# A change to a kernel

A Trainium2 kernel in raw Bass. Each change is traced through the code before it is run; then its result is given, and at the end why.

## The inputs

From the reference program:

~~~python
D_MODEL = 1024
BATCH = 1
SEQ = 256
DEPTH = 2
N_HEADS = 16
HEAD_DIM = D_MODEL // N_HEADS
D_FF = 4 * D_MODEL
N_A_LAYERS = DEPTH // 2
N_B_LAYERS = DEPTH - N_A_LAYERS
MOBA_BLOCK = 256
MOBA_TOPK = 3
MOBA_Q_CHUNK = 16
FOX_Q_BLOCK = 128
RMS_EPS = 1e-6
NEG_INF = -1e30
DEPTH_2 = 1
EXPAND = 2
D_MIX = EXPAND * D_MODEL
D_SSD = D_MIX // 2
D_MLA = D_MIX - D_SSD
SSD_HEAD_DIM = 64
SSD_HEADS = D_SSD // SSD_HEAD_DIM
SSD_GROUPS = 2
SSD_HPG = SSD_HEADS // SSD_GROUPS
SSD_STATE = 128
CONV_WIDTH = 4
CHUNK = 128
MLA_HEADS = 8
QK_NOPE = 64
QK_ROPE = 32
QK_DIM = QK_NOPE + QK_ROPE
V_HEAD = D_MLA // MLA_HEADS
Q_LORA = 384
KV_LORA = 256
ROPE_THETA = 10000.0
Q_BLOCK = 128
D_FF_2 = 2816
N_MOD = 9
EPS = 1e-6
D_CONV = D_SSD + 2 * SSD_GROUPS * SSD_STATE
IN_WIDTHS = (D_SSD, D_SSD, SSD_GROUPS * SSD_STATE, SSD_GROUPS * SSD_STATE,
             SSD_HEADS, Q_LORA, KV_LORA, QK_ROPE)
D_IN_PROJ = sum(IN_WIDTHS)
IN_SPLITS = tuple(int(v) for v in np.cumsum(IN_WIDTHS)[:-1])
def setup_inputs(seed=0):
    out = dict(first_inputs(seed))
    for name, value in second_inputs(seed + 1).items():
        if name != "x":
            out[name + "_2"] = value
    return out
def setup_inputs(seed=0):
    import zlib
    import numpy as np
    out = dict(_drawn_inputs(seed))
    spreads = {}
    factors = {'attn_norm': 8.0,
     'kv_norm': 8.0,
     'mlp_norm': 3.275,
     'final_norm': 2.708,
     'conv_b_2': 7.442,
     'd_skip_2': 7.442,
     'ssd_norm_w_2': 3.302,
     'q_norm_w_2': 8.0,
     'kv_norm_w_2': 3.142,
     'mla_norm_w_2': 3.257,
     'norm_ffn2_2': 3.438}
    for name, (base, spread) in spreads.items():
        noise = np.random.default_rng([zlib.crc32(name.encode()), seed]).standard_normal(out[name].shape)
        drawn = base * np.exp(spread * noise) if base else spread * noise
        out[name] = __import__('jax').numpy.asarray(drawn.astype(out[name].dtype))
    for name, factor in factors.items():
        out[name] = (out[name] * factor).astype(out[name].dtype)
    return out
~~~

## The kernel

This version passes the check below. Parts that the changes do not touch are left out, as marked.

~~~python
from contextlib import ExitStack
import numpy as np
import concourse.bass as bass
from concourse import mybir
ALU = mybir.AluOpType
ACT = mybir.ActivationFunctionType
AX_X = mybir.AxisListType.X
F32 = mybir.dt.float32
F32R = mybir.dt.float32r
I32 = mybir.dt.int32
U32 = mybir.dt.uint32
P = 128
S = 256
TT = S // P
D = 1024
CT = D // P
H = 16
DH = D // H
F1 = 4096
F2 = 2816
HM = 8
# ... lines 22 to 24 left out
VH = 128
# ... lines 26 to 29 left out
SEG = S + P
# ... lines 31 to 37 left out
U_V = 3
# ... lines 39 to 42 left out
WOVEN = 10
# ... lines 44 to 53 left out
U_Z = U_TAIL + 14
U_OUT = U_Z + 4
U_FFN2 = U_OUT + 8
# ... lines 57 to 63 left out
STAGES = ["attn0", "o0", "mlp0", "kv", "q", "o1", "mlp1", "ffn1", "mix", "lat", "mla", "ssd", "ffn2"]
PAIRS = {s: 3 if s == "lat" else 4 for s in STAGES}
PAIR0 = {s: sum(PAIRS[r] for r in STAGES[:i]) for i, s in enumerate(STAGES)}
TR_STAGES = [s for s in STAGES if s not in ("q", "o0", "o1")]
TR0 = {s: sum(PAIRS[r] for r in TR_STAGES[:i]) for i, s in enumerate(TR_STAGES)}
TR0["q"] = TR0["kv"]
# ... lines 70 to 75 stand in the diff
          ("c_2", 8), ("conv_b_2", 12)]
ROWS_B = [("b_ada_2", 72), ("conv_w_2", 48)]
COL_A = {n: sum(k for _, k in ROWS_A[:i]) for i, (n, _) in enumerate(ROWS_A)}
COL_B = {n: sum(k for _, k in ROWS_B[:i]) for i, (n, _) in enumerate(ROWS_B)}
NA = sum(k for _, k in ROWS_A)
# ... lines 81 to 85 left out
def build(nc, t_in, out):
    g = t_in
    with ExitStack() as ctx:
# ... lines 89 to 96 left out
        xn = sb("xn", [P, TT, D])
# ... lines 98 to 103 left out
        work = sb("work", [P, 6 * SEG])
        stage = sb("stage", [P, 11264])
        gB = sb("gB", [P, D])
# ... lines 107 to 121 left out
        sums = sb("sums", [P, 8])
# ... lines 123 to 126 left out
        rs = sb("rs", [P, TT, H])
        rinv = sb("rinv", [P, TT, H])
# ... lines 129 to 135 left out
        ps = ctx.enter_context(nc.psum_tensor("ps", [P, 8, 512], F32))
# ... lines 137 to 153 left out
        xs = st[:, 4096:6144].rearrange("p (t n) -> p t n", t=TT)
# ... lines 155 to 161 left out
        mix_diag = st[:, 10240:11264].rearrange("p (c n) -> p c n", c=CT)
        sq_scratch = st[:, 9216:10240].rearrange("p (t n) -> p t n", t=TT)
# ... lines 164 to 219 left out
        exped = sem("exped")
        p_tr = sem("p_tr")
        p_copied = sem("p_copied")
        pv_done = sem("pv_done")
        o_ready = sem("o_ready")
# ... lines 225 to 236 left out
        gate_done = sem("gate_done")
# ... lines 238 to 284 left out
        y_done = sem("y_done")
        y_ready = sem("y_ready")
        ssd_sq = sem("ssd_sq")
        mla_sq = sem("mla_sq")
# ... lines 289 to 308 left out
        def bank(b, n=512):
            return ps[:, b, 0:n]
        def banks(b, n):
            return ps[:].rearrange("p b n -> p (b n)")[:, 512 * b:512 * b + n]
# ... lines 313 to 336 left out
        def _(sp):
            for t in range(TT):
                sp.dma_start(x[:, t], g["x"][0, t * P:(t + 1) * P, :]).then_inc(x_landed, 16)
            def load(n, s, src, land=None):
# ... lines 341 to 343 left out
                sp.dma_start(w_view(raw, s, kn, w), src).then_inc(w_landed[s], 16)
# ... lines 345 to 415 left out
            for t in range(TT):
                for v in range(2):
                    cols = slice(512 * v, 512 * v + 512)
                    sp.wait_ge(out_ready, 2 * t + v + 1)
                    sp.dma_start(out[0, t * P:(t + 1) * P, cols], x[:, t, cols]).then_inc(stored, 16)
            sp.wait_ge(stored, 32 * TT)
        @block.gpsimd
        def _(pool):
            G = nc.gpsimd
            n = [0]
            def link(ins):
                n[0] += 1
                ins.then_inc(pstep, 1)
                pool.wait_ge(pstep, n[0])
# ... lines 430 to 463 left out
            pool.wait_ge(pv_done, H)
# ... lines 465 to 467 left out
            pool.wait_ge(pv_done, 2 * H)
            fetch_part(ADA0, ADA1)
        @block.scalar
        def _(act):
# ... lines 472 to 488 left out
            def splits(upto):
                while done[0] <= upto:
                    split(done[0], slot(done[0]), unit_size(done[0]))
                    done[0] += 1
            def square(j):
                for t in range(TT):
# ... lines 495 to 498 left out
                    A.activation(xn[:, t], x[:, t], ACT.Square, accum_out=sums[:, t:t + 1]).then_inc(sq_done, 1)
            def gained(stage_name, dst, gain, shift=None, npairs=4, bank_of=TBANK, ntiles=CT, first=0):
                for j in range(first, npairs):
# ... lines 502 to 505 left out
                    for q in range(n):
                        c = 2 * j + q
                        src = ps[:, bank_of[j], q * S:(q + 1) * S]
                        if shift is None:
                            ins = A.activation(dst[:, c], src, ACT.Copy, scale=gain(c))
                        else:
                            ins = A.activation(dst[:, c], src, ACT.Identity, scale=gain(c), bias=shift(c))
                    ins.then_inc(in_hi, 1)
            def scale_rows(idx):
                act.wait_ge(r_ready, idx + 1)
                A.activation(xn[:, 1], x[:, 1], ACT.Copy, scale=newt[:, 2, 1:2]).then_inc(xn1_done, 1)
            def gate_copy(k, factor):
                act.wait_ge(gate_ps, k + 1)
                A.activation(gB[:], banks(0, D), ACT.Copy, scale=factor).then_inc(gate_done, 1)
            def part_squares(b, t):
                for v in range(2):
                    cols = slice(512 * v, 512 * v + 512)
                    act.wait_ge(x_part, 4 * b + 2 * t + v + 1)
                    ins = A.activation(fscr[:, 2 * t + v] if b == 0 else xn[:, t, cols], x[:, t, cols], ACT.Square, scale=D ** -0.5,
                                       accum_out=sums[:, 2 * t + v:2 * t + v + 1])
                if b == 0:
                    for v in range(2):
                        act.wait_ge(xg_part, 2 * t + v + 1)
                        ins = A.activation(fscr[:, 4 + 2 * t + v], xn[:, t, 512 * v:512 * v + 512], ACT.Square, scale=D ** -0.5,
                                           accum_out=sums[:, 4 + 2 * t + v:5 + 2 * t + v])
                ins.then_inc(sq_part, 1)
            def part_norm(b, ahead):
                for t in range(TT):
# ... lines 534 to 537 left out
                    cols = slice(512 * t, D)
                    A.activation(xn[:, t, cols], (xn if b == 0 else x)[:, t, cols], ACT.Copy,
                                 scale=newt[:, 2, t:t + 1]).then_inc(xn_act, 1)
            def plain(h0, j, dst):
                act.wait_ge(pv_done, h0 + 4 * (j + 1))
                A.activation(dst.rearrange("p c n -> p (c n)"), bank(4 + j % 2), ACT.Copy).then_inc(in_hi, 1)
            def head_exp(hg, h, src, scale):
                act.wait_ge(maxed, hg + 1)
                if h >= 2:
                    act.wait_ge(p_tr, hg - 1)
                b = h % 2
                A.activation(pb[:, b, 0:P], src(b)[:, 0:P], ACT.Exp, bias=nmx[:, b, 0:1], scale=scale,
                             accum_out=rs[:, 0, h:h + 1])
                A.activation(pb[:, b, P:SEG], src(b)[:, P:SEG], ACT.Exp, bias=nmx[:, b, 1:2], scale=scale,
                             accum_out=rs[:, 1, h:h + 1]).then_inc(exped, 1)
            def p_copy(hg, h):
                act.wait_ge(p_tr, hg + 1)
                if h >= 2:
                    act.wait_ge(pv_done, hg - 1)
                A.activation(pt[:, h % 2], bank(2 + h % 2, SEG), ACT.Copy).then_inc(p_copied, 1)
            def mla_heads(h0, scale):
                for h in range(HM):
                    head_exp(h0 + h, h, lambda b: bank(b, SEG), scale)
                    if h == 1:
# ... lines 562 to 569 stand in the diff
                if u >= 2:
                    act.wait_ge(conv_out, u - 1)
                for q in range(2):
                    c = 2 * u + q
                    ins = A.activation(conv_buf(u)[:, q], ps[:, X_BANK[u], q * S:(q + 1) * S], ACT.Identity,
# ... lines 575 to 580 left out
            def kv_copy(half):
                act.wait_ge(w_used, U_KV[half] + 1)
                src = banks(0, 768).rearrange("p (h n) -> p h n", h=4)
                A.activation(ktok[:, 0].rearrange("p (h n) -> p h n", h=HM)[:, 4 * half:4 * half + 4, 0:NOPE],
                             src[:, :, 0:NOPE], ACT.Copy)
                A.activation(vm[:, 0].rearrange("p (h n) -> p h n", h=HM)[:, 4 * half:4 * half + 4],
                             src[:, :, NOPE:192], ACT.Copy).then_inc(mq_tok, 1)
            def block_heads(n0, h0, att):
                def p_exp(h):
                    head_exp(h0 + h, h, lambda b: bank(b, SEG), DH ** -0.5)
                splits(n0 + U_V + 5)
                p_exp(0)
                p_exp(1)
                tok_copy(att, 4, vt[:, 0])
                for h in range(H):
                    p_copy(h0 + h, h)
                    if h % 2 == 0 and h < WOVEN:
# ... lines 598 to 607 stand in the diff
                act.wait_ge(r_ready, idx + 1)
                A.activation(dst, banks(b0, dst.shape[1]), ACT.Copy, scale=newt[:, 2, 0:1]).then_inc(tok_copied, 1)
            def chunk(cs, used_units, b, silu, buf):
                cs1 = cs + 1
                act.wait_ge(w_used, used_units)
# ... lines 613 to 615 left out
                if silu:
                    A.activation(hr, bank(b), ACT.Silu).then_inc(gated, 1)
                    act.wait_ge(h_sq, cs1)
                    A.activation(hh[:, buf].rearrange("p c n -> p (c n)"), hs, ACT.Copy).then_inc(h_hi, 1)
                else:
                    A.activation(hr, bank(b), ACT.Relu).then_inc(gated, 1)
                    act.wait_ge(gated, cs1)
                    A.activation(hh[:, buf].rearrange("p c n -> p (c n)"), hr, ACT.Square).then_inc(h_hi, 1)
            def mlp(n0, c0):
                def body(i):
                    for j in range(MLP_BODY):
                        chunk(i * MLP_BODY + (c0 + j), up_end(n0, i, j, 2, MLP_BODY), 4 + j, False, j)
# ... lines 628 to 634 left out
                chunk(c0 + CH1 - 1, n0 + 2 * (CH1 - 1), 4, False, 0)
            def swiglu(n0, c0):
                def body(i):
                    for j in range(FFN_BODY):
# ... lines 639 to 642 left out
                        chunk(i * FFN_BODY + (c0 + j), used, 4 + 2 * j, True, j)
# ... lines 644 to 654 left out
                chunk(c0 + CH2 - 1, n0 + 3 * (CH2 - 1) + 1, 4, True, 0)
            col = lambda tab, cols, name, off=0: (lambda c: tab[:, cols[name] + off + c:cols[name] + off + c + 1])
            def load_rows(tbl, names, row0):
                for name, k in names:
                    v = g[name]
                    src = {1: lambda: v.rearrange("(r n) -> r n", n=P),
# ... lines 661 to 663 left out
                    act.dma_start(rows[row0[name]:row0[name] + k, tbl, :], src).then_inc(landed_, 16)
# ... lines 665 to 721 left out
            A.activation(tail[:, 0], banks(0, TAILW), ACT.Copy).then_inc(tail_act, 1)
            act.wait_ge(tail_act, 1)
            act.wait_ge(tail_dve, 1)
            for t in range(TT):
                A.activation(xn[:, t, 0:QL], tail[:, t, CQ0:CQ0 + QL], ACT.Square, accum_out=sums[:, t:t + 1])
                ins = A.activation(xn[:, t, QL:QL + KVL], tail[:, t, CKV0:CKV0 + KVL], ACT.Square,
                                   accum_out=sums[:, 2 + t:3 + t])
# ... lines 729 to 747 left out
            A.activation(qtok[:, 0], banks(0, 768), ACT.Copy).then_inc(mq_tok, 1)
# ... lines 749 to 764 left out
            A.activation(xs[:, 0], banks(0, D), ACT.Copy).then_inc(xs_tok, 1)
            conv_silu(5)
            splits(U_Z + 3)
            act.wait_ge(w_used, U_Z + 2)
            A.activation(z[:, :, 0:512], ps[:, 6:8], ACT.Silu).then_inc(z_done, 1)
            act.wait_ge(mqk_T, 2)
            for b in range(4):
                ins = A.activation(qTm[0:QK, 2 * b:2 * b + 2], ps[0:QK, b].rearrange("p (h n) -> p h n", h=2), ACT.Copy)
# ... lines 773 to 785 stand in the diff
            act.wait_ge(r_ready, 3)
            A.activation(xn[:, 1], xn[:, 1], ACT.Copy, scale=newt[:, 2, 1:2]).then_inc(mla_act, 1)
            act.wait_ge(ac_done, 1)
            for h in range(H):
                act.wait_ge(row_ps, h + 1)
                if h >= 2:
                    act.wait_ge(dec_m, h - 1)
                b = h % 2
                A.activation(tb[:, b, 0:S], bank(b, S), ACT.Exp, bias=nac[:, 0, h:h + 1])
# ... lines 795 to 800 stand in the diff
                act.wait_ge(y_ready, t + 1)
                for gr in range(2):
                    ins = A.activation(xn[:, t, 512 * gr:512 * gr + 512], xs[:, t, 512 * gr:512 * gr + 512],
                                       ACT.Square, accum_out=sums[:, 2 * t + gr:2 * t + gr + 1])
                ins.then_inc(ssd_sq, 1)
            splits(U_OUT + 4)
# ... lines 807 to 810 left out
            gate_copy(2, 0.5)
# ... lines 812 to 815 left out
        def _(dve):
# ... lines 817 to 819 left out
            def link(ins):
                n[0] += 1
                ins.then_inc(dstep, 1)
                dve.wait_ge(dstep, n[0])
# ... lines 824 to 830 left out
            def splits(upto):
                while done[0] <= upto:
                    split(done[0], slot(done[0]), unit_size(done[0]))
                    done[0] += 1
            norms = [0]
            def rstd(cols, width, ready=None):
                m, guess, y, p = (newt[:, k, 0:cols] for k in range(4))
                link(V.tensor_scalar(m, sums[:, 0:cols], 1.0 / width, EPS, ALU.mult, ALU.add))
                link(V.tensor_scalar(guess.bitcast(U32), m.bitcast(U32), 1, None, ALU.logical_shift_right))
                link(V.tensor_scalar(y.bitcast(I32), guess.bitcast(I32), -1.0, float(0x5F3759DF), ALU.mult, ALU.add))
                for step in range(3):
                    link(V.scalar_tensor_tensor(p, y, -0.5, m, ALU.mult, ALU.mult))
                    link(V.tensor_tensor(p, p, y, ALU.mult))
                    ins = V.scalar_tensor_tensor(y, p, 1.5, y, ALU.add, ALU.mult)
# ... lines 845 to 860 left out
            def norm(j):
                dve.wait_ge(sq_done, 2 * j + 2)
                r = rstd(2, D, r_ready)
                V.tensor_scalar(xn[:, 0], x[:, 0], r[:, 0:1], None, ALU.mult).then_inc(xn_done, 1)
            def flat(a):
                return a.rearrange("p c n -> p (c n)")
            def gained(stage_name, hi, lo, gain, shift=None, npairs=4, bank_of=TBANK, ntiles=CT, first=0):
                for j in range(first, npairs):
                    dve.wait_ge(in_hi, PAIR0[stage_name] + j + 1)
                    for q in range(min(2, ntiles - 2 * j)):
                        c = 2 * j + q
                        src = ps[:, bank_of[j], q * S:(q + 1) * S]
                        if shift is None:
                            ins = V.scalar_tensor_tensor(lo[:, c], src, gain(c), hi[:, c].bitcast(F32),
                                                         ALU.mult, ALU.subtract)
                        else:
                            if j >= 2 and q == 0:
                                dve.wait_ge(in_ready, PAIR0[stage_name] + j - 1)
                            ins = V.tensor_scalar(tmp2[:, j % 2, q * S:(q + 1) * S], src, gain(c), shift(c),
                                                  ALU.mult, ALU.add)
                    if shift is not None:
                        link(ins)
                        ins = V.tensor_tensor(flat(lo[:, 2 * j:2 * j + 2]), tmp2[:, j % 2],
                                              flat(hi[:, 2 * j:2 * j + 2]).bitcast(F32), ALU.subtract)
                    ins.then_inc(in_ready, 1)
            def plain(stage_name, j, hi, lo):
                dve.wait_ge(in_hi, PAIR0[stage_name] + j + 1)
                V.tensor_tensor(flat(lo), bank(4 + j % 2), flat(hi).bitcast(F32), ALU.subtract).then_inc(in_ready, 1)
            def qk_copy(n0, m):
                dve.wait_ge(w_used, n0 + QK_POS[m] + 1)
                dst, quad = (qx if m % 2 else kx), m // 2
                for odd, heads_ in ((0, even_heads), (1, odd_heads)):
                    r = rB[DH * odd:DH * odd + DH].unsqueeze(1).to_broadcast([DH, 2, S])
                    ins = V.tensor_tensor(heads_(dst, quad), qk_half(m, odd), r, ALU.mult)
                ins.then_inc(qk_copied, 1)
            def tok_copy(idx, b0, dst):
                dve.wait_ge(w_used, TOK_END[idx])
                V.tensor_scalar(dst, banks(b0 + 2, dst.shape[1]), newt[:, 2, 1:2], None, ALU.mult).then_inc(tok_copied2, 1)
            def head_max(hg, h, src, scale):
                b = h % 2
                V.reduce_max(mx[:, b, 0:1], src[:, 0:P], AX_X)
                link(V.reduce_max(mx[:, b, 1:2], src[:, P:SEG], AX_X))
# ... lines 903 to 918 stand in the diff
                def p_max(h):
                    dve.wait_ge(scored, h0 + h + 1)
                    head_max(h0 + h, h, bank(h % 2, SEG), scale)
                def normalise(h):
                    dve.wait_ge(exped, h0 + h + 1)
                    link(V.reciprocal(rinv[:, :, h:h + 1], rs[:, :, h:h + 1]))
                    w = pb[:, h % 2]
                    V.tensor_scalar(w[:, 0:P], w[:, 0:P], rinv[:, 0, h:h + 1], None, ALU.mult)
                    V.tensor_scalar(w[:, P:SEG], w[:, P:SEG], rinv[:, 1, h:h + 1], None,
                                    ALU.mult).then_inc(p_normed, 1)
                splits(n0 + U_V + 5)
                p_max(0)
                p_max(1)
# ... lines 932 to 951 stand in the diff
                    dve.wait_ge(scored, h0 + h + 1)
                    head_max(h0 + h, h, bank(h % 2, SEG), scale)
                    if h == 1:
                        splits(U_OUT + 1)
                        dve.wait_ge(w_used, U_Z + 4)
# ... lines 957 to 967 stand in the diff
                    for q in range(2):
                        acc = conv_buf(u)[:, q, k:S]
                        ins = V.scalar_tensor_tensor(acc, ps[:, X_BANK[u], q * S:(q + 1) * S - k], conv_w(3 - k, 2 * u + q),
                                                     acc, ALU.mult, ALU.add)
# ... lines 972 to 979 left out
            def residual(idx):
                for t in range(TT):
                    residual_wait(idx, t)
                    for v, done_ in ((0, x_half), (1, x_ready)):
                        xv = x[:, t, v * 512:v * 512 + 512]
                        V.tensor_tensor(xv, xv, bank(2 * t + v), ALU.add).then_inc(done_, 1)
            def scaled_residual_halves(idx, k):
                for t in range(TT):
                    residual_wait(idx, t)
                    for v, done_ in ((0, x_half), (1, x_ready)):
                        xv = x[:, t, v * 512:v * 512 + 512]
                        V.scalar_tensor_tensor(xv, bank(2 * t + v), rsq[:, k, t:t + 1], xv,
                                               ALU.mult, ALU.add).then_inc(done_, 1)
            def rsqrt(t, parts):
# ... lines 994 to 998 left out
                link(V.tensor_scalar(z.bitcast(I32), guess.bitcast(I32), -1.0, float(0x5F3759DF), ALU.mult, ALU.add))
                V.tensor_scalar(q2, m, 0.0625, None, ALU.mult)
                link(V.tensor_scalar(w, z, z, m, ALU.mult, ALU.mult))
                link(V.scalar_tensor_tensor(z, w, -3.0, z, ALU.add, ALU.mult))
                link(V.tensor_scalar(w, z, z, q1, ALU.mult, ALU.mult))
                link(V.scalar_tensor_tensor(z, w, -3.0, z, ALU.add, ALU.mult))
                V.tensor_scalar(guess, z, -0.125, None, ALU.mult)
                link(V.tensor_scalar(w, z, z, q2, ALU.mult, ALU.mult))
                return V.scalar_tensor_tensor(y, w, -3.0, guess, ALU.add, ALU.mult)
            def part_rstd(b, t):
                def mean(m):
                    a0, a1 = (sums[:, 2 * t + v:2 * t + v + 1] for v in range(2))
                    if b == 0:
                        g0, g1 = (sums[:, 4 + 2 * t + v:5 + 2 * t + v] for v in range(2))
                        e = newt[:, 1, 2 + t:3 + t]
                        V.tensor_scalar(e, a0, a1, EPS, ALU.add, ALU.mult)
                        link(V.tensor_scalar(m, g0, g1, EPS * EPS, ALU.add, ALU.add))
                        link(V.tensor_scalar(m, m, e, None, ALU.add))
                    else:
                        link(V.tensor_scalar(m, a0, a1, EPS, ALU.add, ALU.add))
# ... lines 1019 to 1024 left out
            def gained_parts(idx, k):
                for t in range(TT):
                    residual_wait(idx, t)
                    for v in range(2):
                        xv = x[:, t, v * 512:v * 512 + 512]
                        V.scalar_tensor_tensor(xv, bank(2 * t + v), rsq[:, k, t:t + 1], xv,
                                               ALU.mult, ALU.add).then_inc(x_part, 1)
                    dve.wait_ge(nb_landed, 16)
                    for v in range(2):
                        cols = slice(v * 512, v * 512 + 512)
                        dve.wait_ge(x_part, 2 * t + v + 1)
                        V.tensor_tensor(xn[:, t, cols], x[:, t, cols], nB[:, cols], ALU.mult).then_inc(xg_part, 1)
# ... lines 1037 to 1072 left out
            def gated_part(idx, b, t):
                residual_wait(idx, t)
                n0 = n[0]
                for v in range(2):
                    cols = slice(v * 512, v * 512 + 512)
                    n[0] += 1
                    V.tensor_tensor(xn[:, t, cols], gB[:, cols], bank(2 * t + v), ALU.mult).then_inc(dstep, 1)
                for v in range(2):
                    cols = slice(v * 512, v * 512 + 512)
                    dve.wait_ge(dstep, n0 + v + 1)
                    V.tensor_tensor(x[:, t, cols], x[:, t, cols], xn[:, t, cols], ALU.add).then_inc(x_part, 1)
# ... lines 1084 to 1088 left out
            def chunk(cs, b, silu, buf):
# ... lines 1090 to 1092 left out
                if silu:
                    V.tensor_tensor(hs, hr, bank(b + 1), ALU.mult).then_inc(h_sq, 1)
# ... lines 1095 to 1099 left out
            def mlp(n0, c0, b0, nb):
                def body(i, with_ada=True):
                    k = 0
                    for j in range(MLP_BODY):
                        chunk(i * MLP_BODY + (c0 + j), 4 + j, False, j)
                        for q in range(2):
                            u = n0 + 2 * j + 2 + q
                            split(u + 2 * MLP_BODY * i if isinstance(i, int) else (u, i), slot(u))
                            for _ in range((2, 1, 1)[j] if q else (0, 2, 2)[j]):
                                if with_ada:
                                    ada_add(i + b0, k)
# ... lines 1111 to 1117 left out
                chunk(c0 + CH1 - 1, 4, False, 0)
                ada_out(b0, nb)
            def swiglu(n0, c0):
                def body(i):
                    for j in range(FFN_BODY):
# ... lines 1123 to 1125 left out
                        chunk(i * FFN_BODY + (c0 + j), 4 + 2 * j, True, j)
# ... lines 1127 to 1137 left out
                chunk(c0 + CH2 - 1, 4, True, 0)
            def ada_add(b, c):
# ... lines 1140 to 1145 left out
                else:
                    dve.wait_ge(a_sum, b * CT + c)
                    V.scalar_tensor_tensor(aacc, v, cact[:, c:c + 1], aacc, ALU.mult, ALU.add).then_inc(a_sum, 1)
            def ada_out(b0, count):
                w0 = COL_B["b_ada_2"] + CT * b0
                dve.wait_ge(a_red, b0 + count)
                V.tensor_tensor(modT[:].rearrange("p k n -> p (k n)")[:, CT * b0:CT * (b0 + count)],
                                     ps[:, 7, CT * b0:CT * (b0 + count)], vB[:, w0:w0 + CT * count], ALU.add).then_inc(a_out, 1)
                dve.wait_ge(a_out, 1 if b0 == 0 else 2)
            def modulation(k, normw):
                w0 = COL_A[normw]
                V.scalar_tensor_tensor(mgain[:, k], modT[:, k, CT:2 * CT], 1.0, vA[:, w0:w0 + CT],
                                       ALU.add, ALU.mult).then_inc(mod_done, 1)
            def gate_diag(k, dst=diag):
                V.tensor_tensor(dst, ident[:].unsqueeze(1).to_broadcast([P, CT, P]),
                                modT[:, k, 2 * CT:3 * CT].unsqueeze(2).to_broadcast([P, CT, P]),
                                ALU.mult).then_inc(diag_done, 1)
            def gate_copy(k, b0, factor):
                dve.wait_ge(gate_ps, k + 1)
                V.tensor_scalar(gB[:], banks(b0, D), factor, None, ALU.mult).then_inc(gate_done, 1)
            def log1p(k):
                dve.wait_ge(sp_exp, k)
                V.tensor_scalar(sm[:, 3], sm[:, 2], 1.0, None, ALU.add).then_inc(sp_one, 1)
                dve.wait_ge(sp_one, k)
                link(V.scalar_tensor_tensor(sm[:, 1], sm[:, 3], -1.0, sm[:, 2], ALU.add, ALU.subtract))
                link(V.reciprocal(sm[:, 6], sm[:, 3]))
                link(V.tensor_tensor(sm[:, 1], sm[:, 1], sm[:, 6], ALU.mult))
                dve.wait_ge(sp_ln, k)
# ... lines 1174 to 1183 left out
            V.tensor_copy(vA[:, 0:na], bank(1, na)).then_inc(vecs, 1)
# ... lines 1185 to 1192 left out
            qk_copy(U_ATT0, 0)
# ... lines 1194 to 1198 left out
            qk_copy(U_ATT0, 1)
            splits(4)
            qk_copy(U_ATT0, 2)
# ... lines 1202 to 1204 left out
            V.tensor_tensor(selr[:], ident[:, 0:H], ident[:, 32:32 + H], ALU.add).then_inc(sel_done, 1)
# ... lines 1206 to 1251 left out
            dve.wait_ge(gate_done, 1)
# ... lines 1253 to 1257 left out
            V.tensor_copy(tail[:, 1], banks(2, TAILW)).then_inc(tail_dve, 1)
# ... lines 1259 to 1272 left out
            V.tensor_scalar(sm[:, 3], sm[:, 2], 1.0, None, ALU.add).then_inc(sp_one, 1)
# ... lines 1274 to 1281 left out
            V.tensor_copy(qtok[:, 1], banks(2, 768)).then_inc(mq_tok2, 1)
# ... lines 1283 to 1300 left out
            def kv_copy(half):
                dve.wait_ge(w_used, U_KV[half] + 1)
                src = banks(2, 768).rearrange("p (h n) -> p h n", h=4)
                V.tensor_copy(kt4[:, 1, 4 * half:4 * half + 4, 0:NOPE], src[:, :, 0:NOPE])
                V.tensor_copy(vm[:, 1].rearrange("p (h n) -> p h n", h=HM)[:, 4 * half:4 * half + 4],
                              src[:, :, NOPE:192]).then_inc(mq_tok2, 1)
# ... lines 1307 to 1313 left out
            link(V.scalar_tensor_tensor(sm[:, 1], sm[:, 3], -1.0, sm[:, 2], ALU.add, ALU.subtract))
            link(V.reciprocal(sm[:, 6], sm[:, 3]))
# ... lines 1316 to 1318 left out
            link(V.scalar_tensor_tensor(sm[:, 5], sm[:, 0], 0.0, sm[:, 4], ALU.max, ALU.add))
            dve.wait_ge(al_exp, 1)
            V.scalar_tensor_tensor(by_t(sm[:, 6]), by_t(sm[:, 5]), -1.0,
                                   aexp[:].unsqueeze(1).to_broadcast([P, TT, H]), ALU.mult, ALU.mult).then_inc(ssd_in, 1)
# ... lines 1323 to 1325 left out
            for k, (u, w) in enumerate(((u1, 1), (u2, 0), (u2, 1), (u1, 0))):
                ins = V.tensor_tensor(r4[k], u, sc[:, w], ALU.mult)
            link(ins)
            for t in range(TT):
                wide = [a[:, t:t + 1].to_broadcast([P, HM, 16]) for a in r4]
                V.tensor_tensor(kt4[:, t, :, NOPE:NOPE + 16], wide[0], wide[1], ALU.subtract)
                ins = V.tensor_tensor(kt4[:, t, :, NOPE + 16:QK], wide[2], wide[3], ALU.add)
# ... lines 1333 to 1337 left out
            V.tensor_copy(xs[:, 1], banks(2, D)).then_inc(xs_tok2, 1)
# ... lines 1339 to 1348 left out
            for t in range(TT):
                ins = V.tensor_tensor(by_head(xdt[:, t]), by_head(xs[:, t]),
                                      by_t(sm[:, 5])[:, t].unsqueeze(2).to_broadcast([P, H, DH]), ALU.mult)
            ins.then_inc(xdt_done, 1)
            dve.wait_ge(xdt_done, 1)
            for t in range(TT):
                ins = V.tensor_tensor(by_head(xs[:, t]), by_head(xs[:, t]),
                                hb[:, 3].unsqueeze(2).to_broadcast([P, H, DH]), ALU.mult)
            link(ins)
            splits(U_OUT)
            mla_heads(2 * H, QK ** -0.5)
            dve.wait_ge(cb_ps, 1)
            for gr in range(2):
                V.tensor_copy(cb[:, gr], bank(gr, SEG))
            V.tensor_scalar(sm[:, 7], bank(2, TT * H), -1.0, None, ALU.mult).then_inc(ac_done, 1)
            V.tensor_copy(rowf[0:H, 0:S], ps[0:H, 3, 0:S])
# ... lines 1365 to 1370 stand in the diff
            gate_copy(1, 6, 1.0)
            def add_half(t, v):
                cols = slice(512 * v, 512 * v + 512)
                link(V.tensor_tensor(xs[:, t, cols], xs[:, t, cols], bank(6 - 2 * v + t), ALU.add))
                return V.tensor_tensor(xs[:, t, cols], xs[:, t, cols], z[:, t, cols], ALU.mult)
            for h in range(H):
                dve.wait_ge(dec_exp, h + 1)
                if h >= 2:
                    dve.wait_ge(y_done, h - 1)
                V.tensor_tensor(pb[:, h % 2], tb[:, h % 2], cb[:, h // CT], ALU.mult).then_inc(dec_m, 1)
                if 1 <= h <= 4:
                    gained("mla", bh, bl, gcol("mla_norm_w_2"), first=h - 1, npairs=h, bank_of=MLA_BANK)
                if h in (10, 12):
# ... lines 1384 to 1389 stand in the diff
                add_half(t, 1).then_inc(y_ready, 1)
            dve.wait_ge(ssd_sq, 2)
            r = rstd(4, 512)
            for t in range(TT):
                for gr in range(2):
                    half = xs[:, t, 512 * gr:512 * gr + 512]
                    ins = V.tensor_scalar(half, half, r[:, 2 * t + gr:2 * t + gr + 1], None, ALU.mult)
                ins.then_inc(y_ready, 1)
            splits(U_OUT + 4)
# ... lines 1399 to 1405 left out
            dve.wait_ge(gate_done, 3)
            dve.wait_ge(nb_landed, 32)
            for t in range(TT):
                gated_part(6, PART["out"], t)
                part_rstd(PART["out"], t)
                for v in range(2):
                    cols = slice(v * 512, v * 512 + 512)
                    V.scalar_tensor_tensor(x[:, t, cols], x[:, t, cols], newt[:, 2, t:t + 1], nB[:, cols],
                                           ALU.mult, ALU.mult).then_inc(out_ready, 1)
        @block.tensor
        def _(pe):
# ... lines 1417 to 1492 left out
            def d_units(n0, count, b0, xh, xl, stage_name=None, width=D, start=True):
                for u in range(count):
                    d_unit(n0 + u, slot(n0 + u), b0, 2, width, xh, xl, 2 * u, start and u == 0, u == count - 1,
                           stage_name)
            def transposes(src, ready, bank_of=TBANK, ntiles=CT, before=None):
                for t in range(TT):
                    if isinstance(ready[t], tuple):
                        pe.wait_ge(*ready[t])
                    for c in range(ntiles):
# ... lines 1502 to 1506 left out
                        ins = T.transpose(o, src[:, t, c * P:(c + 1) * P], ident[:])
# ... lines 1508 to 1516 left out
            def part_T(b):
                pe.wait_ge(xn_act, 2 * b + 1)
                for _ in range(3):
                    for c in range(CT):
                        T.transpose(ps[:, TBANK[c // 2], (c % 2) * S:(c % 2) * S + P], xn[:, 0, c * P:(c + 1) * P],
                                    ident[:])
                transposes(xn, [(xn_act, 2 * b + 1), {0: (xn_dve, b + 1), 4: (xn_act, 2 * b + 2)}])
            def mla_heads(h0):
                def weights_T(h):
                    pe.wait_ge(exped, h0 + h + 1)
                    if h >= 2:
                        pe.wait_ge(p_copied, h0 + h - 1)
# ... lines 1529 to 1531 left out
                def values(h):
                    pe.wait_ge(p_copied, h0 + h + 1)
                    half, hc = divmod(h, HM // 2)
                    if h == 0:
                        pe.wait_ge(z_done, 1)
                    elif hc == 0:
                        pe.wait_ge(z_raw, 1)
                    cols = slice(hc * VH, (hc + 1) * VH)
                    pth = pt[:, h % 2]
                    v = [vm[:, t, h * VH:(h + 1) * VH] for t in range(TT)]
                    T.matmul(ps[:, 6 - 2 * half, cols], pth[:, 0:P], v[0], start=True, stop=True)
                    T.matmul(ps[:, 7 - 2 * half, cols], pth[:, P:S], v[0], start=True, stop=False)
                    T.matmul(ps[:, 7 - 2 * half, cols], pth[:, S:SEG], v[1], start=False, stop=True).then_inc(pv_done, 1)
                for h in range(HM):
                    weights_T(h)
                    if h + 2 < HM:
                        mla_score(h + 2).then_inc(scored, 1)
                    if h:
                        values(h - 1)
                values(HM - 1)
            def block_heads(n0, h0, att, stage_name, qh, ql):
                def score(h):
                    if h >= 2:
                        pe.wait_ge(exped, h0 + h - 1)
# ... lines 1556 to 1558 left out
                def weights_T(h):
                    pe.wait_ge(p_normed, h0 + h + 1)
                    if h >= 2:
                        pe.wait_ge(p_copied, h0 + h - 1)
# ... lines 1563 to 1567 left out
                def values(h):
                    pe.wait_ge(p_copied, h0 + h + 1)
                    if h >= 8 and h % 4 == 0:
                        pe.wait_ge(in_ready, PAIR0[stage_name] + h // 4 - 1)
                    r = slice(DH * (h % 2), DH * (h % 2) + DH)
                    c = (h % 4) // 2
                    o = ps[r, 4 + (h // 4) % 2, c * S:(c + 1) * S]
                    pth, v = pt[:, h % 2], [vt[:, t, h * DH:(h + 1) * DH] for t in range(TT)]
                    T.matmul(o, v[0], pth[:, 0:S], start=True, stop=False)
                    T.matmul(o[:, P:S], v[1], pth[:, S:SEG], start=False, stop=True).then_inc(pv_done, 1)
# ... lines 1578 to 1589 left out
                d_unit(n0 + U_V + 3, slot(n0 + U_V + 3), 4, 2, D, ah, al, 6, False, True)
                for h in range(H):
                    if h < WOVEN:
# ... lines 1593 to 1623 left out
            def gate_rows(k, b, src=diag):
                pe.wait_ge(diag_done, k + 1)
                for q in range(2):
                    ins = T.matmul(bank(b[q]), cum[:, P:S],
                                   src[:, 4 * q:4 * q + 4].rearrange("p c n -> p (c n)"), start=True, stop=True)
                ins.then_inc(gate_ps, 1)
# ... lines 1630 to 1635 left out
            def mlp(n0, c0, stage_name, b0, nb):
# ... lines 1637 to 1640 left out
                def body(i, ada=True):
                    st_ = isinstance(i, int)
                    for j in range(MLP_BODY):
# ... lines 1644 to 1652 left out
                        pe.wait_ge(h_ready, i * MLP_BODY + (c0 + j + 1))
# ... lines 1654 to 1665 left out
                pe.wait_ge(h_ready, c0 + CH1)
                last_d_unit(n0 + N_MLP - 1, slot(n0 + N_MLP - 1), hh[:, 0], hl[:, 0], 0)
            def swiglu(n0, c0, stage_name, gates):
# ... lines 1669 to 1674 left out
                def body(i):
                    st_ = isinstance(i, int)
                    for j in range(FFN_BODY):
# ... lines 1678 to 1684 left out
                        pe.wait_ge(h_ready, i * FFN_BODY + (c0 + j + 1))
# ... lines 1686 to 1688 left out
                pe.wait_ge(gate_done, gates)
# ... lines 1690 to 1759 left out
            def heads_T(src):
                for h in range(HM):
                    for t in range(TT):
                        ins = T.transpose(ps[0:QK, h // 2, (h % 2) * S + t * P:(h % 2) * S + (t + 1) * P],
                                          src[:, t, h * QK:(h + 1) * QK], ident[:])
# ... lines 1765 to 1769 left out
            transposes(xn, [(lat_done, 1)] * TT, [0, 1, 2], 5)
# ... lines 1771 to 1808 left out
            for gr in range(2):
                b_g, c_g = bc[:, gr], bc[:, 2 + gr]
                T.matmul(ps[:, gr, 0:S], b_g[:, 0:P], c_g, start=True, stop=True)
                T.matmul(ps[:, gr, S:SEG], b_g[:, P:S], c_g[:, P:S], start=True, stop=True)
            a = sm[:, 6].rearrange("p (t h) -> p t h", t=TT)
            T.matmul(ps[:, 2, 0:H], cum[:, 0:P], a[:, 0], start=True, stop=True)
            T.matmul(ps[:, 2, H:2 * H], cum[:, P:S], a[:, 0], start=True, stop=False)
            T.matmul(ps[:, 2, H:2 * H], cum[:, 0:P], a[:, 1], start=False, stop=True)
            T.matmul(ps[0:H, 3, 0:S], a[:, 0], cum[:], start=True, stop=False)
            T.matmul(ps[0:H, 3, P:S], a[:, 1], cum[:, 0:P], start=False, stop=True).then_inc(cb_ps, 1)
            pe.wait_ge(o_ready, 2)
            gate_rows(1, (6, 7), mix_diag)
            pe.wait_ge(row_f, 2)
            transposes(xn, [(mla_done, 1), (mla_act, 1)], MLA_BANK)
            pe.wait_ge(crow_done, 1)
            pe.wait_ge(xdt_done, 1)
            pe.wait_ge(sel_done, 1)
            def decay_rows(h):
                if h >= 2:
                    pe.wait_ge(dec_exp, h - 1)
                o = bank(h % 2, SEG)
                T.matmul(o, selr[:, h:h + 1].to_broadcast([P, P]), rowc[:], start=True, stop=False)
                T.matmul(outer_blocks(o), identr[:], maskt[:].unsqueeze(1).to_broadcast([P, 2, P]), start=False,
# ... lines 1832 to 1834 left out
            for h in range(H):
                pe.wait_ge(dec_m, h + 1)
                if h + 2 < H:
                    decay_rows(h + 2)
                half, hc = divmod(h, 8)
                if h == 0:
                    pe.wait_ge(gate_done, 2)
                elif hc == 0:
                    pe.wait_ge(in_ready, PAIR0["mla"] + 2)
                cols = slice(hc * DH, (hc + 1) * DH)
                m_, v = pb[:, h % 2], [xdt[:, t, h * DH:(h + 1) * DH] for t in range(TT)]
                T.matmul(ps[:, 6 - 2 * half, cols], m_[:, 0:P], v[0], start=True, stop=True)
                T.matmul(ps[:, 7 - 2 * half, cols], m_[:, P:S], v[0], start=True, stop=False)
                T.matmul(ps[:, 7 - 2 * half, cols], m_[:, S:SEG], v[1], start=False, stop=True).then_inc(y_done, 1)
            pe.wait_ge(in_ready, PAIR0["mla"] + 4)
            for u in range(3):
                d_unit(U_OUT + u, slot(U_OUT + u), 0, 2, D, bh, bl, 2 * u, u == 0, False)
            transposes(xs, [(y_ready, TT + t + 1) for t in range(TT)])
            d_unit(U_OUT + 3, slot(U_OUT + 3), 0, 2, D, bh, bl, 6, False, False)
            for u in range(4, 6):
                d_unit(U_OUT + u, slot(U_OUT + u), 0, 2, D, ah, al, 2 * u - 8, False, False, "ssd")
            last_pair((U_OUT + 6, slot(U_OUT + 6), ah, al, 4), (U_OUT + 7, slot(U_OUT + 7), ah, al, 6),
                      [(in_ready, PAIR0["ssd"] + 3), (in_ready, PAIR0["ssd"] + 4)])
            pe.wait_ge(x_part, 4 * PART["ffn2"] + 2)
            gate_rows(2, (0, 1))
# ... lines 1860 to 1883 left out
~~~

## The check

Each version is built for the chip and then run in the instruction-level simulator with its race detector on. The run must end, and the outputs must be finite and agree with the reference within bounds. A version can fail by a data race, a semaphore race, a deadlock, NaN or inf, wrong values, a read of memory that it has not written, or a refusal by the build. The simulator fills memory that was never written with NaN and refuses most reads of bytes that still belong to an earlier tile. The race detector takes semaphore waits and drains, with what follows from them, as order. Queue order serves between TensorE's matmuls and transposes, except in the row-tile case below; on another engine it does not order a compute instruction's write after an earlier compute instruction's read, whatever the distance. It also counts as data races, when nothing orders them, two engines on one PSUM bank and 32-partition quadrant, reads included; two matmuls from different row tiles of one tiling mode into one bank and quadrant; and two Pool instructions in which different Q7 cores both read or both write the same 16 partitions, the cores being counted from each operand's start partition. A wait on an engine's compute instruction covers its earlier compute instructions. Most reads of SBUF or PSUM bytes last written under another tensor's name are refused, padding included.

## Change 1, to the kernel above

~~~diff
--- before.py
+++ after.py
@@ -70,6 +70,7 @@
 NORMS = ["attn0", "mlp0", "kv", "mlp1", "final", "ffn1", "mix", "ffn2", "out"]
 TBANK = [4, 6, 5, 7]
 MLA_BANK = [4, 5, 2, 3]
+O_PARTS = [(0, 4), (4, 7), (7, 8)]
 PART = {"ffn1": 0, "mix": 1, "ffn2": 2, "out": 3}
 ROWS_A = [("attn_norm", 16), ("mlp_norm", 16), ("kv_norm", 8), ("norm_ffn1_2", 8), ("norm_mix_2", 8),
           ("norm_ffn2_2", 8), ("ssd_norm_w_2", 8), ("mla_norm_w_2", 8), ("q_norm_w_2", 3), ("kv_norm_w_2", 2),
@@ -562,8 +563,6 @@
                         splits(U_OUT + 1)
                     if h:
                         p_copy(h0 + h - 1, h - 1)
-                    if h == 5:
-                        splits(U_OUT + 2)
                 p_copy(h0 + HM - 1, HM - 1)
             def conv_tap0(u):
                 act.wait_ge(w_used, U_X[u] + 1)
@@ -598,10 +597,9 @@
                         splits(n0 + U_V + 6 + h // 2)
                     if h + 2 < H:
                         p_exp(h + 2)
-                    if h == WOVEN + 2:
-                        splits(n0 + U_V + 11)
                     if h >= 5 and h % 4 == 1:
                         plain(h0, h // 4 - 1, hh[:, h // 4 - 1])
+                splits(n0 + U_V + 11)
                 plain(h0, 3, ah[:, 6:8])
             def tok_copy(idx, b0, dst):
                 act.wait_ge(w_used, TOK_END[idx])
@@ -773,13 +771,13 @@
             ins.then_inc(mqk_copied, 1)
             splits(U_OUT)
             mla_heads(2 * H, QK ** -0.5)
-            for half in range(2):
-                if half:
-                    act.wait_ge(mla_sq, 1)
+            for k, (lo, hi) in enumerate(O_PARTS):
+                if k:
+                    act.wait_ge(mla_sq, k)
                 for t in range(TT):
-                    act.wait_ge(o_ready, 2 * half + t + 1)
-                    ins = A.activation(sq_scratch[:, t], xn[:, t, 512 * half:512 * half + 512], ACT.Square,
-                                       accum_out=sums[:, 2 * half + t:2 * half + t + 1])
+                    act.wait_ge(o_ready, 2 * k + t + 1)
+                    ins = A.activation(sq_scratch[:, t, 0:(hi - lo) * VH], xn[:, t, lo * VH:hi * VH], ACT.Square,
+                                       accum_out=sums[:, 2 * k + t:2 * k + t + 1])
                 ins.then_inc(mla_sq, 1)
             act.wait_ge(row_f, 2)
             A.activation(rowc[0:H], rowf[0:H], ACT.Copy).then_inc(crow_hi, 1)
@@ -795,6 +793,7 @@
                 A.activation(tb[:, b, S:SEG], ps[:, b, S:SEG], ACT.Exp, bias=nac[:, 1, h:h + 1]).then_inc(dec_exp, 1)
                 if 1 <= h <= 4:
                     gained("mla", bh, col(vA, COL_A, "mla_norm_w_2"), first=h - 1, npairs=h, bank_of=MLA_BANK)
+            splits(U_OUT + 2)
             act.wait_ge(z_raw, 1)
             A.activation(z[:, :, 512:D], z[:, :, 512:D], ACT.Silu).then_inc(z_done, 1)
             for t in range(TT):
@@ -903,16 +902,15 @@
                 if h >= 2:
                     dve.wait_ge(exped, hg - 1)
                 V.tensor_scalar(nmx[:, b], mx[:, b], -scale, None, ALU.mult).then_inc(maxed, 1)
-            def o_half(hg, count, half):
-                dve.wait_ge(exped, hg)
-                hs_ = slice(half * count // 2, (half + 1) * count // 2)
-                link(V.reciprocal(rinv[:, :, hs_], rs[:, :, hs_]))
-                dve.wait_ge(pv_done, hg)
-                w = D // count
+            def o_part(h0, lo, hi):
+                dve.wait_ge(exped, h0 + hi)
+                link(V.reciprocal(rinv[:, :, lo:hi], rs[:, :, lo:hi]))
+                dve.wait_ge(pv_done, h0 + hi)
+                half, c0 = divmod(lo, HM // 2)
                 for t in range(TT):
-                    V.tensor_tensor(xn[:, t, half * 512:half * 512 + 512].rearrange("p (h n) -> p h n", n=w),
-                                    bank(6 - 2 * half + t).rearrange("p (h n) -> p h n", n=w),
-                                    rinv[:, t, hs_].unsqueeze(2).to_broadcast([P, count // 2, w]),
+                    V.tensor_tensor(xn[:, t, lo * VH:hi * VH].rearrange("p (h n) -> p h n", n=VH),
+                                    ps[:, 6 - 2 * half + t, c0 * VH:(c0 + hi - lo) * VH].rearrange("p (h n) -> p h n", n=VH),
+                                    rinv[:, t, lo:hi].unsqueeze(2).to_broadcast([P, hi - lo, VH]),
                                     ALU.mult).then_inc(o_ready, 1)
             def block_heads(n0, h0, att, stage_name):
                 scale = DH ** -0.5
@@ -932,20 +930,21 @@
                 normalise(0)
                 tok_copy(att, 4, vt[:, 1])
                 for h in range(H):
+                    if h == WOVEN - 1:
+                        qk_copy(n0, 3 + h // 2)
                     if h < WOVEN:
                         normalise(h + 1)
                     if h % 2 == 0 and h < WOVEN:
                         splits(n0 + U_V + 6 + h // 2)
-                    if h % 2 == 1 and h < WOVEN:
+                    if h % 2 == 1 and h < WOVEN - 1:
                         qk_copy(n0, 3 + h // 2)
                     if h + 2 < H:
                         p_max(h + 2)
                     if WOVEN <= h < H - 1:
                         normalise(h + 1)
-                    if h == WOVEN + 3:
-                        splits(n0 + U_V + 11)
-                    if h >= 5 and h % 4 == 1:
+                    if h >= 6 and h % 4 == 2:
                         plain(stage_name, h // 4 - 1, hh[:, h // 4 - 1], hl[:, h // 4 - 1])
+                splits(n0 + U_V + 11)
                 plain(stage_name, 3, ah[:, 6:8], al[:, 6:8])
             def mla_heads(h0, scale):
                 for h in range(HM):
@@ -957,11 +956,9 @@
                         V.tensor_copy(z[:, :, 512:D], ps[:, 4:6]).then_inc(z_raw, 1)
                     if h == 3:
                         gate_diag(1, mix_diag)
-                    if h == 5:
-                        splits(U_OUT + 2)
-                    if h == HM // 2 + 2:
-                        o_half(h0 + HM // 2, HM, 0)
-                o_half(h0 + HM, HM, 1)
+                    if h >= HM - 2:
+                        o_part(h0, *O_PARTS[h - HM + 2])
+                o_part(h0, *O_PARTS[2])
             def conv_taps(u):
                 dve.wait_ge(conv0, u + 1)
                 for k in range(1, 4):
@@ -1365,6 +1362,8 @@
             V.tensor_copy(rowf[0:H, S:SEG], ps[0:H, 3, P:S]).then_inc(row_f, 1)
             dve.wait_ge(mla_sq, 2)
             link(V.tensor_tensor(sums[:, 0:2], sums[:, 0:2], sums[:, 2:4], ALU.add))
+            dve.wait_ge(mla_sq, 3)
+            link(V.tensor_tensor(sums[:, 0:2], sums[:, 0:2], sums[:, 4:6], ALU.add))
             r = rstd(2, D, r_ready)
             V.tensor_scalar(xn[:, 0], xn[:, 0], r[:, 0:1], None, ALU.mult).then_inc(mla_done, 1)
             rows_lo(1)
@@ -1384,6 +1383,7 @@
                     if h == 10:
                         dve.wait_ge(z_done, 1)
                     add_half((h - 10) // 2, 0)
+            splits(U_OUT + 2)
             dve.wait_ge(y_done, H)
             dve.wait_ge(z_done, 2)
             for t in range(TT):
~~~

### Trace

1. The hunks, in order.
- a. `O_PARTS` = (0,4), (4,7), (7,8).
- b. ACT `mla_heads`: `splits(U_OUT + 2)` at h == 5 removed.
- c. ACT `block_heads`: `splits(n0 + U_V + 11)` moves from h == 12 to after the loop.
- d. ACT squares: three parts; `mla_sq` reaches 3, waits on `o_ready` 1..6, `sums` columns 0..5, `sq_scratch` narrower.
- e. ACT: `splits(U_OUT + 2)` after the decay loop.
- f. DVE `o_half` becomes `o_part`: banks 6, 7, 4, 5, `rs`, `rinv`, `xn`, `exped`, `pv_done`, `o_ready`.
- g. DVE `block_heads`: the h == 9 `qk_copy` moves ahead of `normalise`; `plain` moves to h = 6, 10, 14; the split moves after the loop.
- h. DVE `mla_heads`: split removed; `o_part` at h = 6, h = 7 and after the loop.
- i. DVE: wait `mla_sq` 3, add `sums[:, 4:6]`.
- j. DVE: `splits(U_OUT + 2)` after the decay loop.

2. Shapes in f, with HM = 8, VH = 128, h0 = 32.
- Part (0,4): half 0, c0 0, banks 6 and 7, columns 0:512, `xn` 0:512. This equals the old first half, also issued at h = 6.
- Part (4,7): `divmod(4, 4)` = (1, 0), banks 4 and 5, columns 0:384, `xn` 512:896, broadcast [128, 3, 128].
- Part (7,8): `divmod(7, 4)` = (1, 3), banks 4 and 5, columns 384:512, `xn` 896:1024.
PE `values(7)` has half 1, hc 3, `cols` 384:512, banks `6 - 2 * half` = 4 and `7 - 2 * half` = 5. The indices agree. Each `tensor_tensor` has one PSUM input and one SBUF input, which VectorE may take.

3. Is part (4,7) ordered against PE's writes of banks 4 and 5? Its waits are `dve.wait_ge(exped, h0 + hi)` = 39 and `dve.wait_ge(pv_done, h0 + hi)` = 39. `pv_done` stands at 32 after two `block_heads`, and `values(h)` raises it to 33 + h, so 39 is `values(6)`. Heads 4, 5, 6 are complete in columns 0:384; the read-after-write is covered.

PE then runs `values(HM - 1)`. Its only wait is `pe.wait_ge(p_copied, h0 + h + 1)` = 40, since h ≠ 0 and hc = 3 skips both branches. It writes `ps[:, 4, 384:512]` and `ps[:, 5, 384:512]` on all 128 partitions.

4. Does `p_copied` 40 follow from DVE's part (4,7)? It comes from ACT's `p_copy(h0 + HM - 1, HM - 1)`, which waits `p_tr` 40 and `pv_done` `hg - 1` = 38. `p_tr` 40 comes from `weights_T(7)`, waiting `exped` 40 and `p_copied` 38. `exped` 40 comes from `head_exp(39, 7)`, waiting `maxed` 40, which DVE raises in `head_max` at h = 7. In the DVE loop `head_max` comes before `if h >= HM - 2: o_part(...)`. The chain therefore reaches DVE at an instruction ahead of part (4,7) and says nothing of it. ACT's first wait on `o_ready` comes after `mla_heads` ends, so after that `p_copy`.

5. The other direction: does DVE know `values(7)` is complete? It has waited on `pv_done` 39 and `scored` 40. `scored` 40 is `mla_score(7)`, issued at PE trip h = 5, before `values(4)`. `pv_done` 40 is waited only in part (7,8), later. So DVE reads banks 4 and 5 (columns 0:384) while PE may write the same banks (columns 384:512), in all four quadrants, with no order either way. The Trainium skill, "PSUM — Partial Sum Buffer", states that two engines on one bank and quadrant collide even at disjoint columns, and the check counts this as a data race. The old `o_half(h0 + HM, HM, 1)` waited `pv_done` 40 before touching these banks. In time too the two are adjacent: both are released around the end of `values(6)`.

The `start=True` of `values(7)` clears written-bits and not data, by the same page, so columns 0:384 keep their values.

6. Deadlock in h? At h = 6 DVE waits `exped` 36 and `pv_done` 36 as before. At h = 7 it waits 39 after issuing `maxed` 40; `values(6)` needs `p_copied` 39, which needs only `exped` 40 ahead of it on ACT. All are reachable.

7. `rs` and `rinv`. Part (4,7) reads `rs[:, :, 4:7]` after `exped` 39 (head 6), while ACT may write `rs[:, :, 7]`: other bytes of SBUF. Part (7,8) waits `exped` 40. `link` orders each reciprocal before its use.

8. `o_ready` and `mla_sq` (d, i). Six increments, six waits `2 * k + t + 1` = 1..6, all raised by DVE in order. PE's `pe.wait_ge(o_ready, 2)` still means banks 6 and 7 are read out before `gate_rows(1, (6, 7))`. PE's transposes into `MLA_BANK` 4 and 5 wait `mla_done`, which follows `mla_sq` 3, hence `o_ready` 6. `sq_scratch` rewrites are ordered by `act.wait_ge(mla_sq, k)`. ACT writes `sums[:, 4:6]` at k = 2 while DVE may write columns 0:2 and read 2:4: disjoint. Earlier DVE reads of `sums[:, 4:6]` in `part_rstd` precede `o_ready` 5. `sums` has 8 columns. The three partial sums cover 512 + 384 + 128 = 1024 columns.

9. Splits of `U_OUT + 2` (b, e, h, j). The waits inside `split` are left out. PE uses that unit in `d_unit(U_OUT + u, ...)` with u = 2, after its decay loop; both engines issue the split after their own decay loops, which need only `row_ps`, `dec_exp`, `dec_m`, `y_done`. No printed wait forms a cycle. Whether the loader needs this split earlier depends on lines left out.

10. `block_heads` (c, g). `qk_copy` indices: h = 1, 3, 5, 7 give 3, 4, 5, 6; h = 9 gives 7 once, now ahead of `normalise(10)`. It waits `w_used` for the unit woven on PE; the PE loop body is left out, so whether that unit needs `p_normed` for head 10 cannot be decided from the printed lines.

`plain` at h = 6, 10, 14 has j = 0, 1, 2 and waits `in_hi`, raised by ACT at h = 5, 9, 13. PE `values(8)` waits `in_ready` +1, given at DVE h = 6; `values(12)` waits +2, given at h = 10, ahead of `normalise(12)` at h = 11. ACT's `plain` at h = 13 needs `pv_done` h0 + 12, from `values(11)`, needing `normalise(11)` issued at h = 10 before `plain`. DVE j = 2 reads bank 4 after `values(11)`, and `values(12..15)` write bank 5. No conflict appears.

11. Weighing. The bank conflict of steps 3 to 5 rests on printed lines only and is unordered on every schedule, in MLA head 7. Steps 9 and 10 leave a deadlock possible only through unseen lines, and nothing printed points to one. The forecast is a data race on PSUM banks 4 and 5 between part (4,7) on VectorE and `values(7)` on TensorE.

Verdict before the run: it fails with a data race (chance of passing: 6 in 100).

### Result

The version failed with a data race.

~~~text
PsumBankConflict: PSUM bank conflict (core 0): DVE READ(ps) and the earlier PE WRITE(ps) both use PSUM bank 4, partitions 0-31, and nothing orders them: the earlier instruction is PE instruction #5975 and engine DVE is only synchronized with PE instructions through #5974.
Prior Instruction I-9191 :  PE Matmult wait:S[p_copied]>=40 out=[dt.float32@ps_set+2432:[[4096, 128], [1, 128]]] in=[dt.float32@stage_set+7040:[[11264, 128], [1, 128]], dt.float32@work_set+1920:[[2304, 128], [1, 128]]] start_tensor_calc=True stop_tensor_calc=True tile_size=(128, 128) tile_position=(0, 0) 
Current Instruction I-3780 : DVE TensorTensor wait:S[pv_done]>=39 out=[dt.float32@xn_set+512:[[2048, 128], [1, 384]]] in=[dt.float32@ps_set+2048:[[4096, 128], [1, 384]], dt.float32@rinv_set+4:[[32, 128], [1, 3], [0, 128]]] op=AluOpType.mult  update:S[o_ready]++1
~~~

## Trying a fix

Steps 3 to 5 found this: the DVE read waiting `pv_done` 39 is part (4,7); PE #5975, waiting `p_copied` 40, is `values(7)` writing bank 4. The repair makes `values(7)` wait for `o_ready` 4, which keeps the early part; a later read would lose it.

~~~diff
--- before.py
+++ after.py
@@ -1537,4 +1537,6 @@
                     elif hc == 0:
                         pe.wait_ge(z_raw, 1)
+                    elif h == O_PARTS[2][0]:
+                        pe.wait_ge(o_ready, 4)
                     cols = slice(hc * VH, (hc + 1) * VH)
                     pth = pt[:, h % 2]
~~~

`o_ready` 4 comes from the last read of part (4,7), so both banks are free before `values(7)`. That part needs only `exped` 39 and `pv_done` 39, and DVE reaches it with `scored` 40 from PE trip 5, so no cycle forms. `o_ready` 5 and 6 follow `pv_done` 40 and hence the new wait. The remaining risk is the delayed split of `U_OUT + 2`, whose inner waits are left out; a pass is likely. Chance of passing: 84 in 100.

The patched version passed the check.

The run confirms that `pe.wait_ge(o_ready, 4)` closes the conflict and that the delayed splits pass; it was not run on a chip. The patch cures the fault: the early part (4,7) stays, but head 7's matmuls no longer overlap its reads. Writing head 7 to banks 6 and 7 after `o_ready` 2, with its read moved to match, is another place to mend, which would allow that overlap. `gate_rows(1, (6, 7))`, whose own wait is `o_ready` 2, would then have to wait for that read too. This was not run.

## Why change 1 failed

The rule is in the check and the Trainium skill, "PSUM — Partial Sum Buffer": two engines on one bank and quadrant collide even at disjoint columns. In the kernel above, `o_half(h0 + HM, HM, 1)` waited for all eight heads before reading banks 4 and 5. On a chip the same page reports `PSUM_COLLISION` and wrong reads when such accesses overlap (not run here).

The trace in hindsight. Steps 3 to 5 decided it. Step 6 names for `p_copied` 39 only what stands ahead of it on ACT; `p_copy(38, 6)` itself also waits `p_tr` 39 and `pv_done` 37. Both are reachable, so the finding holds. Step 9 is false where it says that the decay loops need only `row_ps`, `dec_exp`, `dec_m`, `y_done`: the DVE loop also waits `in_hi` inside `gained("mla", ...)` and `z_done` 1 at h == 10. Steps 9 and 10 left doubts that rested on left-out lines. The patched version keeps the moved splits and the reordered `qk_copy` and `plain` and ran to the end, so none of them deadlocks in the check.

To carry over. When a PSUM evacuation is cut into finer parts so that it starts earlier, check each part against the matmuls still to come into the same bank and quadrant, not only against the columns it reads.
